# A change to a kernel

A Trainium2 kernel in raw Bass. Each change is traced through the code before it is run; then its result is given, and at the end why.

## The inputs

From the reference program:

~~~python
D_MODEL = 2048
BATCH = 1
SEQ = 128
DEPTH = 1
DEC_BATCH = 1
DEC_SEQ = 128
PAST_LEN = 128
GRID_W = 64
NA_HEADS = 16
NA_HEAD_DIM = D_MODEL // NA_HEADS
NA_WIDTH = NA_HEADS * NA_HEAD_DIM
NA_WIN_ROWS = 8
NA_WIN_COLS = 16
Q_BLOCK = 128
SSD_D_INNER = 2 * D_MODEL
SSD_HEAD_DIM = 64
SSD_HEADS = SSD_D_INNER // SSD_HEAD_DIM
SSD_GROUPS = 8
SSD_STATE = 128
SSD_CONV = 5
SSD_CHUNK = 128
SSD_CONV_CH = SSD_D_INNER + 2 * SSD_GROUPS * SSD_STATE
PEER_HEADS = 8
PEER_KEY_DIM = 256
PEER_N_KEYS = 128
PEER_N_EXPERTS = PEER_N_KEYS * PEER_N_KEYS
PEER_TOPK = 16
PEER_TOKEN_BLOCK = 128
N_BRANCHES = 2
IN_SPLITS = (NA_WIDTH, 2 * NA_WIDTH, 3 * NA_WIDTH,
             3 * NA_WIDTH + SSD_D_INNER,
             3 * NA_WIDTH + SSD_D_INNER + SSD_CONV_CH,
             3 * NA_WIDTH + SSD_D_INNER + SSD_CONV_CH + 2 * SSD_HEADS)
IN_COLS = 3 * NA_WIDTH + SSD_D_INNER + SSD_CONV_CH + 2 * SSD_HEADS + N_BRANCHES * D_MODEL
RMS_EPS = 1e-6
~~~

The reference program's inputs, by name, type and shape:

~~~text
x_prompt: float32 [1, 128, 2048]
x_sample: float32 [1, 128, 2048]
c: float32 [1, 2048]
c_ctx: float32 [2048]
cache_na_k: float32 [1, 1, 128, 16, 128]
cache_na_v: float32 [1, 1, 128, 16, 128]
state_ssd_fwd: float32 [1, 1, 64, 64, 128]
state_ssd_bwd: float32 [1, 1, 64, 64, 128]
ada_w: float32 [1, 2048, 12288]
ada_b: float32 [1, 12288]
norm1_g: float32 [1, 2048]
norm2_g: float32 [1, 2048]
w_in: float32 [1, 2048, 20608]
conv_w: float32 [1, 5, 6144]
conv_b: float32 [1, 6144]
na_rpb: float32 [1, 16, 15, 31]
ssd_a_log: float32 [1, 2, 64]
ssd_dt_bias: float32 [1, 2, 64]
ssd_d: float32 [1, 64]
ssd_norm_g: float32 [1, 4096]
w_na_proj: float32 [1, 2048, 2048]
w_ssd_proj: float32 [1, 4096, 2048]
w_out: float32 [1, 2048, 2048]
peer_wq: float32 [1, 2048, 2048]
peer_keys: float32 [1, 8, 2, 128, 128]
peer_u: float32 [1, 16384, 2048]
peer_v: float32 [1, 16384, 2048]
final_g: float32 [2048]
~~~

## The kernel

This version passes the check below. Parts that the changes do not touch are left out, as marked.

~~~python
from contextlib import ExitStack
import concourse.bass as bass
from concourse import mybir
ALU = mybir.AluOpType
ACT = mybir.ActivationFunctionType
AX = mybir.AxisListType
F32 = mybir.dt.float32
F32R = mybir.dt.float32r
U32 = mybir.dt.uint32
P = 128
D = 2048
KT = D // P
NS = 2
T = NS * P
CH = 512
SLOTS = 4
HALVES = 2 * SLOTS
# ... lines 18 to 23 left out
D_IN = 2 * D
# ... lines 25 to 29 left out
TOPK = 16
SEL = PEER_HEADS * TOPK
PICKS = 2 * TOPK
# ... lines 33 to 37 left out
V_REST = D - V_DENSE
N_KEYS = 128
BATCH = 4
BATCHES = P // BATCH
NEG = -1.0e30
LOWEST = -3.0e38
SCALE = float(P) ** -0.5
COL_Z = 3 * D
COL_XBC = COL_Z + D_IN
COL_DT = COL_XBC + CONV_CH
# ... lines 48 to 54 stand in the diff
        seq.extend((kind, j, s) for s in range(slots))
    def paired(kind, j, a):
        for s in range(SLOTS):
            seq.extend(((kind, j, s), ("ada", a, s)))
    for q in range(4):
        alone("ada", q)
        alone("ada", 4 + q)
    for j in range(4):
        for n, kind in enumerate(("q", "k", "v")):
# ... lines 64 to 81 left out
    for j in range(4):
        alone("wq", j)
    return seq
SPINE = spine()
HALF = [(kind, j, 2 * s + n) for kind, j, s in SPINE for n in range(2)]
N_HALVES = len(HALF)
FIRST = {}
LAST = {}
# ... lines 90 to 95 stand in the diff
    number, by_act, by_dve = {}, [], []
    a = v = c = 0
    for kind, j, s in SPINE:
        if s or kind == "ada":
            continue
        if kind == "ssd" and j % 2:
            number[(kind, j)] = c - 1
            continue
# ... lines 104 to 120 left out
    if kind in ("q", "k", "v") and j:
# ... lines 122 to 127 left out
def steps_of(eng, sem, before=0):
    count = [before]
# ... lines 130 to 133 left out
    def link(ins):
        eng.wait_ge(sem, mark(ins))
    return mark, link
def program(nc, a, o):
    ctx = ExitStack()
    with ctx:
        base = 16512
        def at(name, shape, dtype, kib):
            return nc.alloc_sbuf_tensor_at(name, shape, dtype, offset=base + int(kib * 1024))
        def sem(name):
            return ctx.enter_context(nc.semaphore(name))
        raw = at("raw", [P, SLOTS, 4 * CH], F32, 0)
        w_lo = at("w_lo", [P, RING, 2 * CH], F32R, 32)
        w_hi = at("w_hi", [P, RING, 2 * CH], F32R, 191)
        h_hi = at("h_hi", [P, KT, T], F32R, 48)
        h_lo = at("h_lo", [P, KT, T], F32R, 64)
        ident = at("ident", [P, P], F32, 144)
        up_eq = at("up_eq", [P, P], F32, 144.5)
        low_eq = at("low_eq", [P, P], F32, 145)
        low_st = at("low_st", [P, P], F32, 145.5)
        up_st = at("up_st", [P, P], F32, 146)
        window = at("window", [P, 2, GRID_W], F32, 146.5)
# ... lines 156 to 169 stand in the diff
        mod_tmp = at("mod_tmp", [P, 2, 4, T], F32, 160)
        qk_f = at("qk_f", [P, 2, 8, T], F32, 80)
        v_t = at("v_t", [P, NS, D], F32, 96)
        na_hi_e = at("na_hi_e", [P, 2, T], F32R, 112)
        na_lo_e = at("na_lo_e", [P, 2, T], F32R, 114)
        vc_t = at("vc_t", [P, NA_HEADS, P], F32, 128)
        kc_f = at("kc_f", [P, NA_HEADS, P], F32, 136)
        bias_w = at("bias_w", [P, NA_HEADS, 2, GRID_W], F32, 152)
# ... lines 178 to 181 left out
        xs_t = at("xs_t", [P, NS, CH], F32, 92)
# ... lines 183 to 185 left out
        xdt = at("xdt", [P, 2, CH], F32, 124)
        xdec = at("xdec", [P, 2, CH], F32, 128)
        y_w = at("y_w", [P, NS, CH], F32, 132)
        z_g = at("z_g", [P, NS, CH], F32, 136)
        s0_t = at("s0_t", [P, 2, CH], F32, 140)
# ... lines 191 to 193 left out
        y_t = at("y_t", [P, CH], F32, 164)
        sq_j = at("sq_j", [P, CH], F32, 166)
# ... lines 196 to 204 left out
        gate_buf = at("gate_buf", [P, 2, NS, CH], F32, 174.5)
        na_hi = at("na_hi", [P, KT, T], F32R, 80)
        na_lo = at("na_lo", [P, KT, T], F32R, 96)
        y_hi = at("y_hi", [P, NS, 2 * KT, P], F32R, 112)
        y_lo = at("y_lo", [P, NS, 2 * KT, P], F32R, 152)
        gate_n = at("gate_n", [P, 2, 4, T], F32, 48)
        gate_y = at("gate_y", [P, 2, 4, T], F32, 104)
        gated = at("gated", [P, 4, T], F32, 184)
        mix_f = at("mix_f", [P, KT, T], F32, 64)
# ... lines 214 to 220 stand in the diff
        sq2_j = at("sq2_j", [P, NS, CH], F32, 168)
        keys_t = at("keys_t", [P, 2 * PEER_HEADS, P], F32, 176)
        peer_q = at("peer_q", [P, 2, 4, T], F32, 152)
        score = at("score", [P, NS, 2 * PEER_HEADS, P], F32, 112)
        cand = at("cand", [P, 2, TOPK * TOPK], F32, 160)
        hot = at("hot", [P, PICKS, TOPK], F32, 162)
        top_v = at("top_v", [P, 4, TOPK], F32, 164)
        top_i = at("top_i", [P, 4, TOPK], U32, 164.25)
        top_f = at("top_f", [P, 4, TOPK], F32, 164.5)
        cand_v = at("cand_v", [P, 2, TOPK], F32, 164.75)
        cand_i = at("cand_i", [P, 2, TOPK], U32, 164.875)
# ... lines 232 to 243 left out
        iota_r = at("iota_r", [P, P], F32, 144.5)
        u_ring = [at(f"u_ring{s}", [P, U_RING, D], F32, 64 * s) for s in range(NS)]
        coef_d = at("coef_d", [P, NS, N_KEYS, P], F32, 0)
        v_raw = [at(f"v_raw{n}", [P, V_DENSE], F32, kib) for n, kib in enumerate((191, 196.15625, 145, 177))]
        v_hi = at("v_hi", [P, 2, V_DENSE], F32R, 152)
        v_lo = at("v_lo", [P, 2, V_DENSE], F32R, 128)
        c_hi = at("c_hi", [P, 2, NS, P], F32R, 162.5)
        c_lo = at("c_lo", [P, 2, NS, P], F32R, 164.5)
# ... lines 252 to 265 stand in the diff
        y_hi_rows = nc.dram_tensor("y_hi_rows", (P, NS, 2 * KT, P), F32R, kind="Internal").ap()
        y_lo_rows = nc.dram_tensor("y_lo_rows", (P, NS, 2 * KT, P), F32R, kind="Internal").ap()
        x2_rows = nc.dram_tensor("x2_rows", (P, NS, D), F32, kind="Internal").ap()
        raw_full = [sem(f"raw_full{n}") for n in range(SLOTS)]
        hi_done = sem("hi_done")
        lo_done = sem("lo_done")
        split_used = sem("split_used")
        evac_a = sem("evac_a")
        evac_v = sem("evac_v")
# ... lines 275 to 281 stand in the diff
        row_saved = [sem(f"row_saved{n}") for n in range(2)]
        mod_ready = sem("mod_ready")
        sumsq = sem("sumsq")
        rms_done = sem("rms_done")
        diag_done = sem("diag_done")
        nt_full = sem("nt_full")
        nt_mod = sem("nt_mod")
        nt_hi = sem("nt_hi")
# ... lines 290 to 345 left out
        g1_in = sem("g1_in")
# ... lines 347 to 379 left out
        g2_in = sem("g2_in")
# ... lines 381 to 390 left out
        place = {0: (1, 0), 1: (1, 48), 2: (2, 0), 3: (2, 48), 4: (3, 0), "bias": (3, 48)}
        ada_no = {a_: i for i, a_ in enumerate(ADA_ORDER)}
        ada_bank = lambda i: psum[i % 2] if i < 8 else psum[4]
        turn_spot = lambda i: psum[2 + i % 2][:, 0:8] if i < 8 else psum[4][:, 0:8]
        turned_rows = [i for i in range(24) if i < 8 or ADA_ORDER[i] in range(12, 20)]
        saved_rows = [i for i in range(24) if i not in turned_rows]
        block = ctx.enter_context(nc.Block())
        @block.sync
# ... lines 399 to 406 stand in the diff
            sp.wait_ge(chosen, 4 * NS)
            sp.wait_ge(split_used, N_HALVES)
            sp.wait_ge(x2_saved, 16)
            for i in range(N_KEYS):
                if i == TABLE - 1:
                    sp.wait_ge(scat_done, NS * BATCHES)
                if i >= TABLE:
                    sp.wait_ge(v_hi_done, i - TABLE + 1)
                    sp.wait_ge(v_lo_done, i - TABLE + 1)
# ... lines 416 to 423 stand in the diff
                    sp.dma_start(x3_t[:], x2_rows).then_inc(x3_in, 16)
            for s, name in enumerate(("y_prompt", "y_sample")):
                sp.wait_ge(out_ready, s + 1)
                sp.dma_start(o[name][0], out_t[:, s, :]).then_inc(out_saved, 16)
            sp.wait_ge(out_saved, 32)
            sp.wait_ge(v_saved, 16)
            sp.wait_ge(k_saved, 16 * 4)
            sp.wait_ge(st_saved, 32 * GROUPS)
        @block.gpsimd
        def _(pool):
            for t, value in ((ident, 0.0), (up_eq, 1.0), (low_eq, 1.0), (low_st, 1.0), (up_st, 1.0),
                             (window, 0.0), (comb, 0.0), (comb_b, 0.0)):
                pool.memset(t[:], value).then_inc(pool_const, 1)
            for n in range(TOPK):
                pool.memset(small[:, 32 + n:33 + n], float(n)).then_inc(pool_const, 1)
            _, link = steps_of(pool, pool_const, before=8 + TOPK)
            pool.wait_ge(pool_const, 8 + TOPK)
            def select(out, pattern, op, fill, start, step):
# ... lines 442 to 449 stand in the diff
            select(up_st[:], [[1, P]], ALU.is_gt, 0.0, 0, -1)
            edge = GRID_W - WIN_COLS
            for half in range(2):
# ... lines 453 to 460 stand in the diff
            pool.dma_start(bias_w[:], a["bias"]).then_inc(cache_in, 16)
            for n, x in enumerate((a["ssd_dt_bias"][0, 0], a["ssd_dt_bias"][0, 1], a["ssd_a_log"][0, 0],
                                   a["ssd_a_log"][0, 1], a["ssd_d"][0])):
                pool.dma_start(dt_par[:, n, :], x.partition_broadcast(P)).then_inc(dtp_in, 16)
            def save_head(h):
                pool.wait_ge(att_hi, h + 1)
                pool.wait_ge(att_lo, h + 1)
                pool.dma_start(na_hi_rows[:, h, :], na_hi_e[:, h % 2]).then_inc(na_saved[h % 2], 16)
# ... lines 469 to 485 left out
            def masked(g, s):
# ... lines 487 to 489 left out
                for d, mask in enumerate((low_st, up_st)):
# ... lines 491 to 526 left out
            pool.dma_start(y_lo[:], y_lo_rows).then_inc(y_in, 16)
            pool.wait_ge(split_used, LAST["gates", 7] + 1)
            for j in range(4):
                if j >= 2:
                    pool.wait_ge(evac_v, DVE_DUE[ACC_OF["nap", j - 2]])
                pool.dma_start(gate_n[:, j % 2], gate_rows[j]).then_inc(gate_in[j % 2], 16)
            pool.wait_ge(evac_v, DVE_DUE[ACC_OF["nap", 3]])
            for j in range(2):
                pool.dma_start(gate_y[:, j % 2], gate_rows[4 + j]).then_inc(gate_in[j % 2], 16)
# ... lines 536 to 544 stand in the diff
            pool.wait_ge(split_used, LAST["ssd", 7] + 1)
            pool.dma_start(keys_t[:], a["keys"]).then_inc(keys_in, 16)
            pool.iota(iota_r[:], [[1, P]], base=0, channel_multiplier=0, allow_small_or_imprecise_dtypes=True) \
                .then_inc(iota_done, 1)
            def gather_u(s, k):
                e = s * SEL + k
                if e >= U_RING:
                    pool.wait_ge(u_used, e - U_RING + 1)
                pool.indirect_dma_start(u_ring[s][:, e % U_RING], None, a["peer_u"][0], bass.IndirectOffsetOnAxis(
# ... lines 554 to 560 left out
            pool.wait_ge(split_used, N_HALVES)
# ... lines 562 to 572 left out
                gather_v(e)
            pool.wait_ge(u_used, NS * SEL)
            for e in range(2, 4):
                gather_v(e)
            pool.wait_ge(pick_turn, NS)
            for e in range(4, NS * SEL):
                gather_v(e)
        @block.scalar
# ... lines 581 to 599 stand in the diff
                if before:
# ... lines 601 to 612 stand in the diff
            def exponentials(h):
                act.wait_ge(att_m, 4 * h + 4)
                act.activation(soft[:, 0], soft[:, 0], ACT.Exp, bias=stats[:, 0:1], accum_out=stats[:, 2:3]) \
                    .then_inc(att_e, 1)
                act.activation(soft[:, 1:3], soft[:, 1:3], ACT.Exp, bias=stats[:, 1:2], accum_out=stats[:, 3:4]) \
                    .then_inc(att_e, 1)
            def turned(h):
                act.wait_ge(att_pt, h + 1)
                if h:
                    act.wait_ge(att_o, h)
                act.activation(soft_t[:], psum[7][:, 0:3 * P].rearrange("p (a b) -> p a b", a=3), ACT.Copy) \
                    .then_inc(att_pc, 1)
            def head_hi(h):
# ... lines 626 to 628 left out
                act.activation(na_hi_e[:, h % 2], psum[5][:, 0:T], ACT.Copy).then_inc(att_hi, 1)
            def done(kind, j):
                act.wait_ge(split_used, LAST[kind, j] + 1)
                return acc[ACC_OF[kind, j] % 2]
            def conv_act(n, out):
                act.wait_ge(conv_done, n + 1)
                act.activation(out, conv[:], ACT.Silu).then_inc(conv_silu, 1)
            def b_copied_to(j):
                act.wait_ge(b_turn, j + 1)
                act.activation(b_t[:, 4 * j:4 * j + 4].rearrange("p a b -> p (a b)"), psum[4][:], ACT.Copy) \
# ... lines 639 to 650 left out
            def turned_xs(g, s):
# ... lines 652 to 655 left out
                act.activation(xs_t[:, s], psum[6][:], ACT.Copy).then_inc(turn_copied, 1)
            def norm(g, s):
# ... lines 658 to 661 left out
                act.activation(small[:, 10 + s:11 + s], small[:, 8 + s:9 + s], ACT.Ln, bias=EPS, scale=1.0 / CH) \
# ... lines 663 to 667 left out
                act.activation(y_w[:, s], y_w[:, s], ACT.Copy, scale=small[:, 10 + s:11 + s]).then_inc(ssd_yn, 1)
            def result_hi(g, s):
# ... lines 670 to 673 left out
                for b in range(4):
                    ins = act.activation(y_hi_e[:, s, b], psum[7][:, b * P:(b + 1) * P], ACT.Copy,
                                         scale=par_f[:, 1, 96 + 4 * g + b:97 + 4 * g + b])
# ... lines 677 to 679 left out
            def final_states(g):
# ... lines 681 to 683 left out
                for d in range(2):
                    ins = act.activation(st_out[:, d].rearrange("p a b -> p (a b)"), psum[4 + d][:], ACT.Copy)
# ... lines 686 to 711 left out
            def side(n):
                kind, j, h = HALF[n]
# ... lines 714 to 725 left out
                if kind == "ada":
                    i = ada_no[j]
                    if i == 0 and h == 2:
                        act.wait_ge(pool_const, 9 + TOPK)
                        act.activation(ident_r[:], ident[:], ACT.Copy)
# ... lines 731 to 735 left out
                        act.activation(small[:, 2:4], small[:, 0:2], ACT.Sqrt, bias=EPS, scale=1.0 / D) \
# ... lines 737 to 743 left out
                elif kind in ("q", "k") and h == 7:
# ... lines 745 to 749 left out
                    act.activation(qk_f[:, j % 2, first:first + 2, :], bank[0][:].rearrange("p (b t) -> p b t", b=2),
                                   ACT.Copy).then_inc(evac_a, 1)
                elif kind == "v" and h == 7:
                    bank = done(kind, j)
                    act.activation(v_t[:, 0, j * CH:(j + 1) * CH], bank[0][:], ACT.Copy).then_inc(evac_a, 1)
# ... lines 755 to 779 left out
                elif kind == "z" and h == 7:
# ... lines 781 to 783 left out
                    for s in range(NS):
                        ins = act.activation(z_g[:, s], bank[s][:], ACT.Silu)
# ... lines 786 to 788 left out
                elif kind == "gates" and h == 7:
# ... lines 790 to 796 left out
                    for n_ in range(2):
                        ins = act.activation(gate_buf[:, j % 2, n_, :], bank[n_][:], ACT.Sigmoid)
# ... lines 799 to 802 left out
                elif kind == "ssd" and j % 2 and h == 7:
                    p = j // 2
                    act.wait_ge(mix_sum, p + 1)
                    act.activation(mix_hi[:, 4 * p:4 * p + 4], mix_f[:, 4 * p:4 * p + 4], ACT.Copy).then_inc(mix_split, 1)
                elif kind == "out":
                    if h == 3:
# ... lines 809 to 811 left out
                        for s in range(NS):
                            ins = act.activation(g1_b[:, j % 2, s], psum[4 + s][:], ACT.Copy)
                        ins.then_inc(g1_copied, 1)
                    elif h == 7:
                        act.wait_ge(x2_ready, j + 1)
                        for s in range(NS):
                            act.activation(sq2_j[:, s], x2_t[:, s, j * CH:(j + 1) * CH], ACT.Square,
                                           accum_out=small[:, 48 + 4 * s + j:49 + 4 * s + j]).then_inc(sumsq, 1)
                        if j == 3:
                            act.wait_ge(sum_done, 1)
                            act.activation(small[:, 58:60], small[:, 56:58], ACT.Sqrt, bias=EPS, scale=1.0 / D) \
# ... lines 823 to 825 left out
                elif kind == "wq":
# ... lines 827 to 830 left out
                    if h == 7:
# ... lines 832 to 834 left out
                        act.activation(peer_q[:, j % 2, 0:2, :], bank[0][:].rearrange("p (b t) -> p b t", b=2),
                                       ACT.Copy).then_inc(evac_a, 1)
            def scores_in(j):
                act.wait_ge(score_done, j + 1)
                for s in range(NS):
                    ins = act.activation(score[:, s, 4 * j:4 * j + 4].rearrange("p a b -> p (a b)"),
                                         psum[4 + 2 * (j % 2) + s][:], ACT.Copy)
# ... lines 842 to 848 left out
            for q in range(4):
                act.wait_ge(h2_turn, q + 1)
                for s in range(NS):
                    ins = act.activation(h2_t[:, s, q * CH:(q + 1) * CH], psum[2 * (q % 2) + s][:], ACT.Copy)
# ... lines 853 to 856 left out
            def dense_hi(i):
# ... lines 858 to 860 left out
                act.activation(v_hi[:, i % 2], v_raw[i % TABLE][:], ACT.Copy).then_inc(v_hi_done, 1)
            def coef_hi(i):
                if i >= 2:
                    act.wait_ge(dense_done, i - 1)
                act.activation(c_hi[:, i % 2], coef_d[:, :, i, :], ACT.Copy).then_inc(c_hi_done, 1)
            def scatter_copy(s, b):
                q = s * BATCHES + b
                act.wait_ge(scat_done, q + 1)
                act.activation(coef_d[:, s, :, b * BATCH:(b + 1) * BATCH],
                               psum[6 + q % 2][:].rearrange("p (i t) -> p i t", t=BATCH), ACT.Copy).then_inc(scat_copied, 1)
# ... lines 871 to 882 left out
            for s in range(NS):
# ... lines 884 to 886 left out
                act.activation(pick_t[:].rearrange("p a b -> p (a b)"), psum[6][:, 0:3 * P], ACT.Copy).then_inc(pick_ready, 1)
# ... lines 888 to 896 left out
            for i in range(N_KEYS):
# ... lines 898 to 900 left out
                if 68 <= i < 76:
                    n = i - 68
                    act.wait_ge(g2_bc, n + 1)
                    act.activation(g2_b[:, n // 4, (n % 4) * CH:(n % 4 + 1) * CH], psum[6 + n % 2][:], ACT.Copy) \
                        .then_inc(g2_copied, 1)
            for s in range(NS):
                act.wait_ge(x3_ready, s + 1)
                act.activation(out_t[:, s], x3_t[:, s], ACT.Square, accum_out=small[:, 20 + s:21 + s]).then_inc(x3_rms, 1)
                act.wait_ge(x3_rms, 2 * s + 1)
                act.activation(small[:, 22 + s:23 + s], small[:, 20 + s:21 + s], ACT.Sqrt, bias=EPS, scale=1.0 / D) \
                    .then_inc(x3_rms, 1)
        @block.vector
# ... lines 913 to 926 stand in the diff
                    dve.wait_ge(pool_const, 9 + TOPK)
                link(dve.reciprocal(small[:, col:col + 2], small[:, col:col + 2]))
                for s in range(NS):
                    ins = dve.tensor_scalar(diag[:, s], ident[:], small[:, col + s:col + s + 1], None, ALU.mult)
                ins.then_inc(diag_done, 1)
            def mod_sum(i):
                b = 4 * ADA_ORDER[i]
                dve.wait_ge(ada_turn, turned_rows.index(i) + 1)
                dve.tensor_tensor(mod_f[:, b:b + 4, :], turn_spot(i).rearrange("p (b s) -> p b s", b=4),
                                  par_f[:, 0, b:b + 4].unsqueeze(2).broadcast_to([P, 4, NS]), ALU.add) \
                    .then_inc(mod_ready, 1)
                dve.wait_ge(mod_ready, turned_rows.index(i) + 1)
            def scale_of(norm, b, n):
                k = KT * (1 + 3 * norm) + b
                g = par_f[:, 0, 96 + norm * KT + b:96 + norm * KT + b + n].unsqueeze(2).broadcast_to([P, n, NS])
                link(dve.scalar_tensor_tensor(out=scale_f[:, norm, b:b + n], in0=mod_f[:, k:k + n, :], scalar=1.0, in1=g,
                                              op0=ALU.add, op1=ALU.mult))
            def modulate(norm, q):
# ... lines 945 to 947 left out
                for k in range(4):
                    for s in range(NS):
# ... lines 950 to 952 left out
                        ins = dve.tensor_scalar(mod_tmp[:, q % 2, k, s * P:(s + 1) * P], bank[:, at_:at_ + P],
                                                scale_f[:, norm, b, s:s + 1], mod_f[:, 3 * KT * norm + b, s:s + 1],
                                                ALU.mult, ALU.add)
                ins.then_inc(nt_mod, 1)
            def modulated_lo(norm, q):
                dve.wait_ge(nt_hi, 4 * norm + q + 1)
                dve.tensor_tensor(h_lo[:, 4 * q:4 * q + 4, :], mod_tmp[:, q % 2], h_hi[:, 4 * q:4 * q + 4, :].bitcast(F32),
                                  ALU.subtract).then_inc(nt_lo, 1)
            def bias_sum(n):
                dve.wait_ge(cache_in, 16 * 3)
                dve.wait_ge(pool_const, POOL_CONST)
# ... lines 964 to 986 left out
            def head_lo(h):
                dve.wait_ge(att_hi, h + 1)
                dve.tensor_tensor(na_lo_e[:, h % 2], psum[5][:, 0:T], na_hi_e[:, h % 2].bitcast(F32), ALU.subtract) \
                    .then_inc(att_lo, 1)
            def done(kind, j):
                dve.wait_ge(split_used, LAST[kind, j] + 1)
                return acc[ACC_OF[kind, j] % 2]
            last_tap = {}
            def convolve(kind, j, piece):
# ... lines 996 to 1003 left out
                def column(tap, b):
                    r, at_ = place[tap]
                    return par_f[:, r, 4 * col + at_ + b:4 * col + at_ + b + 1]
# ... lines 1007 to 1029 left out
            def masked(g):
# ... lines 1031 to 1033 left out
                for s in range(NS):
                    for d, mask in enumerate((up_eq, low_eq)):
# ... lines 1036 to 1087 left out
            def result_lo(g, s):
                dve.wait_ge(ssd_yhi, 2 * g + s + 1)
                for b in range(4):
                    ins = dve.scalar_tensor_tensor(out=y_lo_e[:, s, b], in0=psum[7][:, b * P:(b + 1) * P],
                                                   scalar=par_f[:, 1, 96 + 4 * g + b:97 + 4 * g + b],
                                                   in1=y_hi_e[:, s, b].bitcast(F32), op0=ALU.mult, op1=ALU.subtract)
# ... lines 1094 to 1159 left out
            def choose(s, j, between):
# ... lines 1161 to 1163 left out
                full = [P, 2, TOPK, TOPK]
                link(dve.tensor_tensor(cand[:].rearrange("p h (i j) -> p h i j", i=TOPK),
# ... lines 1166 to 1169 left out
                dve.tensor_tensor(gate_t[:, s, mine].rearrange("p (h k) -> p h k", h=2), cand_v[:],
                                  cand_v[:, :, 0:1].broadcast_to([P, 2, TOPK]), ALU.subtract).then_inc(gate_max, 1)
                flat = cand_i[:].rearrange("p h k -> p (h k)")
                dve.tensor_scalar(part_i[:, 0], flat, 4, None, ALU.logical_shift_right)
                dve.tensor_scalar(part_i[:, 1], flat, TOPK - 1, None, ALU.bitwise_and)
# ... lines 1175 to 1177 left out
                iota = small[:, 32:32 + TOPK].unsqueeze(1).broadcast_to([P, PICKS, TOPK])
                for q in range(2):
                    link(dve.tensor_tensor(hot[:], part_f[:, q].unsqueeze(2).broadcast_to([P, PICKS, TOPK]), iota,
# ... lines 1181 to 1188 left out
            def normalise(s):
# ... lines 1190 to 1193 left out
                link(dve.tensor_tensor(gate, gate, gate_sum[:].unsqueeze(2).broadcast_to([P, PEER_HEADS, TOPK]), ALU.mult))
            def side(n):
                kind, j, h = HALF[n]
# ... lines 1197 to 1208 left out
                if kind == "ada":
# ... lines 1210 to 1234 left out
                elif kind == "v" and h == 7:
                    bank = done(kind, j)
                    dve.tensor_copy(v_t[:, 1, j * CH:(j + 1) * CH], bank[1][:]).then_inc(evac_v, 1)
                elif kind == "bc":
                    if j and h < 4:
                        convolve("bc", j - 1, h)
                    if j == 0:
# ... lines 1242 to 1248 left out
                        elif h == 2:
                            mod_sum(19)
                            scale_of(1, 0, KT)
# ... lines 1252 to 1267 left out
                    for b in range(2):
                        ins = dve.tensor_tensor(mix_f[:, 4 * j + 2 * b:4 * j + 2 * b + 2, :],
                                                bank[b][:].rearrange("p (b t) -> p b t", b=2),
                                                gate_n[:, j % 2, 2 * b:2 * b + 2], ALU.mult)
                    ins.then_inc(evac_v, 1)
                elif kind == "ssd" and j % 2 and h == 7:
                    bank = done(kind, j)
                    p = j // 2
# ... lines 1276 to 1282 stand in the diff
                    ins.then_inc(evac_v, 1)
                    dve.wait_ge(evac_v, DVE_DUE[ACC_OF[kind, j]])
                    m = mix_f[:, 4 * p:4 * p + 4]
                    dve.tensor_tensor(m, m, gated[:], ALU.add).then_inc(mix_sum, 1)
                    dve.wait_ge(mix_sum, p + 1)
                    dve.wait_ge(mix_split, p + 1)
                    dve.tensor_tensor(mix_lo[:, 4 * p:4 * p + 4], m, mix_hi[:, 4 * p:4 * p + 4].bitcast(F32),
                                      ALU.subtract).then_inc(mix_ready, 1)
                elif kind == "out" and h == 7:
# ... lines 1292 to 1299 left out
                    x = x2_t[:, :, j * CH:(j + 1) * CH]
# ... lines 1301 to 1376 left out
            def dense_lo(i):
# ... lines 1378 to 1380 left out
                dve.tensor_tensor(v_lo[:, i % 2], v_raw[i % TABLE][:], v_hi[:, i % 2].bitcast(F32), ALU.subtract) \
                    .then_inc(v_lo_done, 1)
            def coef_lo(i):
                dve.wait_ge(c_hi_done, i + 1)
                dve.tensor_tensor(c_lo[:, i % 2], coef_d[:, :, i, :], c_hi[:, i % 2].bitcast(F32), ALU.subtract) \
# ... lines 1386 to 1425 left out
                link(ins)
                dve.tensor_tensor(x3_t[:, s], x3_t[:, s], out_t[:, s], ALU.add).then_inc(x3_ready, 1)
            for s in range(NS):
                dve.wait_ge(x3_rms, 2 * s + 2)
                link(dve.reciprocal(small[:, 22 + s:23 + s], small[:, 22 + s:23 + s]))
                dve.wait_ge(final_in, 16)
                dve.scalar_tensor_tensor(out=out_t[:, s], in0=x3_t[:, s], scalar=small[:, 22 + s:23 + s],
                                         in1=final_b[:], op0=ALU.mult, op1=ALU.mult).then_inc(out_ready, 1)
# ... lines 1434 to 1440 stand in the diff
                per, last = 2 * CH // width, KT - 1
                for kk in range(per):
                    k = per * h + kk
                    col = slice(kk * width, (kk + 1) * width)
                    for s in range(NS):
                        t = slice(s * P, (s + 1) * P)
                        for m, (x, w) in enumerate(((x_lo, hi), (x_hi, lo), (x_hi, hi))):
                            ins = pe.matmul(bank[s][:, 0:width], x[:, k, t], w[:, col], start=k == 0 and m == 0,
                                            stop=k == last and m == 2)
                ins.then_inc(split_used, 1)
            def features_out(n, bank, x_hi, x_lo, k0=0, start=True, stop=True):
                kind, j, h = HALF[n]
                hi, lo = tiles(n)
                for kk in range(2):
                    k = 2 * h + kk
                    for b in range(4):
                        col = slice(kk * CH + b * P, kk * CH + (b + 1) * P)
                        spot = bank[b // 2][:, (b % 2) * T:(b % 2 + 1) * T]
                        for m, (w, x) in enumerate(((hi, x_lo), (lo, x_hi), (hi, x_hi))):
                            moving = x[:, k0 + k, :] if x.shape[1] == KT else x[:, :, k0 + k, :]
                            ins = pe.matmul(spot if x.shape[1] == KT else spot.rearrange("p (s t) -> p s t", s=NS),
                                            w[:, col], moving, start=start and k == 0 and m == 0 and b % 2 == 0,
                                            stop=stop and k == KT - 1 and m == 2, skip_group_check=True)
                ins.then_inc(split_used, 1)
# ... lines 1465 to 1471 stand in the diff
                    elif i >= 8:
                        pe.wait_ge(ada_row, i)
                        if i - 1 in turned_rows:
# ... lines 1475 to 1488 stand in the diff
                if tau >= 2:
                    pe.wait_ge(mod_ready, tau - 1)
                if tau == 0:
                    pe.wait_ge(pool_const, 11 + TOPK)
                for b in range(4):
                    ins = pe.matmul(turn_spot(i)[:, 2 * b:2 * b + 2], row[:, i % 2, b * P:(b + 1) * P], comb[:],
                                    start=True, stop=True)
                ins.then_inc(ada_turn, 1)
            def norm_turn(norm, q, x):
                if q >= 2:
                    pe.wait_ge(nt_mod, 4 * norm + q - 1)
                pe.wait_ge(diag_done, norm + 1)
                for k in range(4):
                    for s in range(NS):
                        at_ = (k % 2) * T + s * P
# ... lines 1504 to 1542 left out
            def decay_sums():
                pe.wait_ge(dt_ready, 3)
                pe.wait_ge(att_lo, NA_HEADS)
                for n, (s, d, mask) in enumerate(((1, 0, up_eq), (1, 1, low_eq), (0, 0, low_st), (0, 1, up_st))):
# ... lines 1547 to 1635 left out
            def spread_g1(j):
                if j == 0:
                    pe.wait_ge(g1_in, 32)
                    pe.wait_ge(pool_const, POOL_CONST)
                else:
                    pe.wait_ge(g1_copied, j)
                for s in range(NS):
                    ins = pe.matmul(psum[4 + s][:], comb_b[:, s], g_rows[:, j * CH:(j + 1) * CH], start=True, stop=True)
# ... lines 1644 to 1656 left out
            def before(n):
                kind, j, h = HALF[n]
                if h == 0 and kind != "ada" and not (kind == "ssd" and j % 2):
# ... lines 1660 to 1676 left out
            def work(n):
                kind, j, h = HALF[n]
                if kind == "ada":
# ... lines 1680 to 1690 left out
                elif kind == "ssd":
                    features_out(n, bank, y_hi, y_lo, k0=KT * (j % 2), start=j % 2 == 0, stop=j % 2 == 1)
                elif kind == "out":
                    tokens_out(n, bank, mix_hi, mix_lo)
            def side(n):
                kind, j, h = HALF[n]
# ... lines 1697 to 1708 left out
                if kind == "ada":
# ... lines 1710 to 1729 left out
                        spread_g1(j)
                    if j == 3 and h == 7:
                        norm_turn(1, 0, x2_t)
                        norm_turn(1, 1, x2_t)
                elif kind == "wq":
                    if j == 0 and h in (0, 2):
                        norm_turn(1, 2 + h // 2, x2_t)
                    if j and h == 1:
# ... lines 1738 to 1744 stand in the diff
            for q in range(4):
                if q >= 2:
                    pe.wait_ge(h2_copied, q - 1)
                for s in range(NS):
                    for k in range(4):
                        for m, x in enumerate((h_lo, h_hi)):
                            ins = pe.matmul(psum[2 * (q % 2) + s][:, k * P:(k + 1) * P], x[:, 4 * q + k, s * P:(s + 1) * P],
                                            ident_r[:], start=m == 0, stop=m == 1)
                ins.then_inc(h2_turn, 1)
            def turn_picks(s):
# ... lines 1755 to 1757 left out
                for n, x in enumerate((keyf[:, s, 0], keyf[:, s, 1], coef_p[:, s])):
# ... lines 1759 to 1779 left out
            for i in range(N_KEYS):
                pe.wait_ge(v_lo_done, i + 1)
                pe.wait_ge(c_lo_done, i + 1)
                for s in range(NS):
                    for n in range(3):
                        col = slice(n * V_N, (n + 1) * V_N)
                        for m, (c_, v_) in enumerate(((c_lo, v_hi), (c_hi, v_lo), (c_hi, v_hi))):
# ... lines 1787 to 1789 left out
                if 64 <= i < 72:
                    n = i - 64
                    if n == 0:
                        pe.wait_ge(g2_in, 32)
                    if n >= 2:
                        pe.wait_ge(g2_copied, n - 1)
                    pe.matmul(psum[6 + n % 2][:], comb_b[:, n // 4], g2_rows[:, (n % 4) * CH:(n % 4 + 1) * CH],
                              start=True, stop=True).then_inc(g2_bc, 1)
OUTPUTS = [("y_prompt", (1, P, D)), ("y_sample", (1, P, D)),
           ("new_na_k", (NA_HEADS, P, P)), ("new_na_v", (1, 1, P, NA_HEADS, P)),
           ("new_ssd_fwd", (1, 1, SSD_HEADS, HD, P)), ("new_ssd_bwd", (1, 1, SSD_HEADS, HD, P))]
PLAIN = ("x_prompt", "x_sample", "cache_na_v", "ada_b", "ssd_a_log", "ssd_dt_bias", "ssd_d", "peer_u", "final_g")
def weight_tiles(inputs):
    import numpy as np
    w = {name: np.asarray(inputs[name])[0] for name in ("ada_w", "w_in", "w_na_proj", "w_ssd_proj", "w_out", "peer_wq")}
    where = {"ada": ("ada_w", 0), "q": ("w_in", 0), "k": ("w_in", D), "v": ("w_in", 2 * D), "z": ("w_in", COL_Z),
             "xs": ("w_in", COL_XBC), "bc": ("w_in", COL_XBC + D_IN), "gates": ("w_in", COL_GATES),
             "nap": ("w_na_proj", 0), "out": ("w_out", 0), "wq": ("peer_wq", 0)}
    tiles = np.empty((len(SPINE), P, 4 * CH), np.float32)
    for n, (kind, j, s) in enumerate(SPINE):
        if kind == "dt":
            block = w["w_in"][:, COL_DT:COL_DT + P].reshape(KT, P, P)
        elif kind == "ssd":
            row0 = D * (j % 2) + s * 4 * P
            block = w["w_ssd_proj"][row0:row0 + 4 * P, j // 2 * CH:(j // 2 + 1) * CH].reshape(4, P, CH)
        else:
            name, col = where[kind]
            block = w[name][s * 4 * P:(s + 1) * 4 * P, col + j * CH:col + (j + 1) * CH].reshape(4, P, CH)
        tiles[n].reshape(P, block.shape[0], block.shape[2])[:] = block.transpose(1, 0, 2)
    return tiles
def parameter_columns(inputs):
# ... lines 1821 to 1825 left out
    for n, xs in enumerate(((g("ada_b")[0], g("norm1_g")[0], g("norm2_g")[0]), (taps[0], taps[1], g("ssd_norm_g")[0]),
# ... lines 1827 to 1837 left out
def kernel(**inputs):
# ... lines 1839 to 1843 left out
    states = np.stack([np.asarray(inputs[f"state_ssd_{d}"])[0, 0].reshape(GROUPS, CH, P) for d in ("fwd", "bwd")])
    laid = {name: inputs[name] for name in PLAIN}
    laid.update(tiles=weight_tiles(inputs), par=parameter_columns(inputs), bias=position_bias(inputs),
# ... lines 1847 to 1849 left out
    arrays, ins = {}, {}
    for name, value in laid.items():
        arrays[f"in_{name}"] = np.ascontiguousarray(value)
        ins[name] = nc.dram_tensor(f"in_{name}", arrays[f"in_{name}"].shape, F32, kind="ExternalInput").ap()
    outs = {name: nc.dram_tensor(f"out_{name}", shape, F32, kind="ExternalOutput").ap() for name, shape in OUTPUTS}
# ... lines 1855 to 1859 left out
~~~

## The check

Each version is built for the chip and then run in the instruction-level simulator with its race detector on. The run must end, and the outputs must be finite and agree with the reference within bounds. A version can fail by a data race, a semaphore race, a deadlock, NaN or inf, wrong values, a read of memory that it has not written, or a refusal by the build. The simulator fills memory that was never written with NaN and refuses most reads of bytes that still belong to an earlier tile.

## Change 1, to the kernel above

~~~diff
--- before.py
+++ after.py
@@ -48,7 +48,7 @@
 COL_GATES = COL_DT + 2 * SSD_HEADS
 RING = 4
 LEAD = 3
-POOL_CONST = 8 + TOPK + 1 + 2 + 4 + 4 + 3
+POOL_CONST = 8 + TOPK + 1 + 4 + 4 + 4 + 5
 def spine():
     seq = []
     def alone(kind, j, slots=SLOTS):
@@ -90,6 +90,8 @@
 for _n, (_kind, _j, _h) in enumerate(HALF):
     FIRST.setdefault((_kind, _j), _n)
     LAST[(_kind, _j)] = _n
+SPLIT = [n for n, (kind, j, h) in enumerate(HALF) if kind != "ada"]
+SPLIT_NO = {n: i for i, n in enumerate(SPLIT)}
 ADA_ORDER = [0, 4, 1, 5, 2, 6, 3, 7] + list(range(8, 24))
 WINDOWS = GROUPS + 1
 def accumulators():
@@ -156,14 +158,13 @@
         par_f = at("par_f", [P, 4, P], F32, 147)
         mod_f = at("mod_f", [P, 96, NS], F32, 149)
         scale_f = at("scale_f", [P, 2, KT, NS], F32, 149.75)
-        silu_c = at("silu_c", [P, NS, KT], F32, 150)
-        c4 = at("c4", [P, KT, 4], F32R, 150.25)
-        comb = at("comb", [4, NS], F32, 150.5)
-        comb_b = at("comb_b", [5, NS, P], F32, 150.5625)
+        c_k = at("c_k", [P, KT, NS], F32, 150.25)
+        comb = at("comb", [P, NS], F32, 150.5)
+        comb_b = at("comb_b", [9, NS, P], F32, 150.5625)
         small = at("small", [P, 64], F32, 151.5625)
         stats = at("stats", [P, 4], F32, 151.9375)
         ident_r = at("ident_r", [P, P], F32R, 207.25)
-        row = at("row", [4, 2, CH], F32, 187)
+        row = at("row", [P, 2, CH], F32, 187)
         diag = at("diag", [P, NS, P], F32, 173)
         x_t = at("x_t", [P, NS, D], F32, 96)
         junk = at("junk", [P, NS, D], F32, 112)
@@ -214,7 +215,7 @@
         mix_lo = at("mix_lo", [P, KT, T], F32R, 64)
         mix_hi = at("mix_hi", [P, KT, T], F32R, 48)
         x2_t = at("x2_t", [P, NS, D], F32, 80)
-        g_rows = at("g_rows", [5, D], F32, 96)
+        g_rows = at("g_rows", [9, D], F32, 96)
         g1_b = at("g1_b", [P, 2, NS, CH], F32, 152)
         res = at("res", [P, NS, CH], F32, 184)
         h2_t = at("h2_t", [P, NS, D], F32, 128)
@@ -252,14 +253,14 @@
         v_got = [at(f"v_got{n}", [P, V_REST], F32, kib) for n, kib in
                  enumerate((185, 187.84375, 138.3125, 141.15625, 169))]
         peer_g = at("peer_g", [P, NS, V_REST], F32, 201.5)
-        g2_rows = at("g2_rows", [5, D], F32, 0)
+        g2_rows = at("g2_rows", [9, D], F32, 0)
         final_b = at("final_b", [P, D], F32, 8)
         g2_b = at("g2_b", [P, NS, D], F32, 16)
         x3_t = at("x3_t", [P, NS, D], F32, 32)
         out_t = at("out_t", [P, NS, D], F32, 64)
         psum = [ctx.enter_context(nc.psum_tensor(f"bank{n}", [P, 512], F32)) for n in range(8)]
         acc = [[psum[0], psum[1]], [psum[2], psum[3]]]
-        mod_rows = nc.dram_tensor("mod_rows", (4, 6 * D), F32, kind="Internal").ap()
+        mod_rows = nc.dram_tensor("mod_rows", (8, 6 * D), F32, kind="Internal").ap()
         gate_rows = nc.dram_tensor("gate_rows", (8, P, 4, T), F32, kind="Internal").ap()
         na_hi_rows = nc.dram_tensor("na_hi_rows", (P, KT, T), F32R, kind="Internal").ap()
         na_lo_rows = nc.dram_tensor("na_lo_rows", (P, KT, T), F32R, kind="Internal").ap()
@@ -275,7 +276,7 @@
         pool_const = sem("pool_const")
         par_in = sem("par_in")
         x_in = sem("x_in")
-        c_silu = sem("c_silu")
+        bank_zero = sem("bank_zero")
         c_ready = sem("c_ready")
         ada_row = sem("ada_row")
         ada_turn = sem("ada_turn")
@@ -399,8 +400,12 @@
         def _(sp):
             for n in range(len(SPINE)):
                 if n >= SLOTS:
-                    sp.wait_ge(hi_done, 2 * (n - SLOTS) + 2)
-                    sp.wait_ge(lo_done, 2 * (n - SLOTS) + 2)
+                    last = 2 * (n - SLOTS) + 1
+                    if last in SPLIT_NO:
+                        sp.wait_ge(hi_done, SPLIT_NO[last] + 1)
+                        sp.wait_ge(lo_done, SPLIT_NO[last] + 1)
+                    else:
+                        sp.wait_ge(split_used, last + 1)
                 sp.dma_start(raw[:, n % SLOTS, :], a["tiles"][n]).then_inc(raw_full[n % SLOTS], 16)
             sp.wait_ge(x2_ready, 4)
             sp.dma_start(x2_rows, x2_t[:]).then_inc(x2_saved, 16)
@@ -416,8 +421,8 @@
                 sp.dma_start(v_raw[i % TABLE][:], a["v_dense"][i * P:(i + 1) * P, :]).then_inc(v_full[i % TABLE], 16)
                 if i == 34:
                     sp.wait_ge(dense_done, 32)
-                    sp.dma_start(g2_rows[0:4], mod_rows[:, 5 * D:6 * D]).then_inc(g2_in, 16)
-                    sp.dma_start(g2_rows[4:5], a["ada_b"][:, 5 * D:6 * D]).then_inc(g2_in, 16)
+                    sp.dma_start(g2_rows[0:8], mod_rows[:, 5 * D:6 * D]).then_inc(g2_in, 16)
+                    sp.dma_start(g2_rows[8:9], a["ada_b"][:, 5 * D:6 * D]).then_inc(g2_in, 16)
                     sp.dma_start(final_b[:], a["final_g"].partition_broadcast(P)).then_inc(final_in, 16)
                 if i == 98:
                     sp.wait_ge(dense_done, 96)
@@ -442,8 +447,8 @@
                 link(pool.affine_select(out=out, in_=out, pattern=pattern, compare_op=op, fill=fill,
                                         base=start, channel_multiplier=step))
             select(ident[:], [[-1, P]], ALU.not_equal, 1.0, 0, 1)
-            for n in range(2):
-                select(comb[:], [[-1, NS]], ALU.not_equal, 1.0, -2 * n, 1)
+            for n in range(4):
+                select(comb[:], [[-1, NS]], ALU.not_equal, 1.0, -32 * n, 1)
             select(up_eq[:], [[1, P]], ALU.is_ge, 0.0, 0, -1)
             select(low_eq[:], [[-1, P]], ALU.is_ge, 0.0, 0, 1)
             select(low_st[:], [[-1, P]], ALU.is_gt, 0.0, 0, 1)
@@ -453,8 +458,8 @@
                 w = window[half * GRID_W:(half + 1) * GRID_W]
                 select(w[:, :, 0:edge], [[0, 2], [1, edge]], ALU.is_ge, NEG, WIN_COLS // 2, -1)
                 select(w[:, :, WIN_COLS:], [[0, 2], [-1, edge]], ALU.is_ge, NEG, WIN_COLS // 2 - 1 - WIN_COLS, 1)
-            for n in range(3):
-                select(comb_b[:], [[-1 if n < 2 else 0, NS], [0, P]], ALU.not_equal, 1.0, -2 * n, 1)
+            for n in range(5):
+                select(comb_b[:], [[-1 if n < 4 else 0, NS], [0, P]], ALU.not_equal, 1.0, -2 * n, 1)
             pool.wait_ge(nt_lo, 4)
             pool.dma_start(kc_f[:], a["kc_t"]).then_inc(cache_in, 16)
             pool.dma_start(vc_t[:], a["cache_na_v"][0, 0]).then_inc(cache_in, 16)
@@ -536,9 +541,9 @@
             for s, name in enumerate(("x_prompt", "x_sample")):
                 pool.dma_start(x2_t[:, s, :], a[name][0]).then_inc(x2_in, 16)
             for n in range(2):
-                pool.wait_ge(row_saved[n], 16 * len([i for i in saved_rows if i % 2 == n]))
-            pool.dma_start(g_rows[0:4, :], mod_rows[:, 2 * D:3 * D]).then_inc(g1_in, 16)
-            pool.dma_start(g_rows[4:5, :], a["ada_b"][:, 2 * D:3 * D]).then_inc(g1_in, 16)
+                pool.wait_ge(row_saved[n], 64 * len([i for i in saved_rows if i % 2 == n]))
+            pool.dma_start(g_rows[0:8, :], mod_rows[:, 2 * D:3 * D]).then_inc(g1_in, 16)
+            pool.dma_start(g_rows[8:9, :], a["ada_b"][:, 2 * D:3 * D]).then_inc(g1_in, 16)
             for j in range(2, 4):
                 pool.wait_ge(evac_v, DVE_DUE[ACC_OF["ssd", 2 * j - 4]])
                 pool.dma_start(gate_y[:, j % 2], gate_rows[4 + j]).then_inc(gate_in[j % 2], 16)
@@ -581,19 +586,20 @@
         def _(act):
             _, link = steps_of(act, act_chain)
             def split(n):
-                slot = n // 2
+                if n not in SPLIT_NO:
+                    return
+                slot, i = n // 2, SPLIT_NO[n]
                 if n % 2 == 0:
                     act.wait_ge(raw_full[slot % SLOTS], 16 * (slot // SLOTS) + 16)
-                if n >= RING:
-                    act.wait_ge(split_used, n - RING + 1)
-                act.activation(w_hi[:, n % RING], raw[:, slot % SLOTS, (n % 2) * 2 * CH:(n % 2 + 1) * 2 * CH], ACT.Copy) \
+                if i >= RING:
+                    act.wait_ge(split_used, SPLIT[i - RING] + 1)
+                act.activation(w_hi[:, i % RING], raw[:, slot % SLOTS, (n % 2) * 2 * CH:(n % 2 + 1) * 2 * CH], ACT.Copy) \
                     .then_inc(hi_done, 1)
             act.dma_start(par_f[:], a["par"]).then_inc(par_in, 16)
             for s, name in enumerate(("x_prompt", "x_sample")):
                 act.dma_start(x_t[:, s, :], a[name][0]).then_inc(x_in, 16)
             act.wait_ge(par_in, 16)
-            link(act.activation(silu_c[:], par_f[:, 2, 96:P].rearrange("p (s k) -> p s k", s=NS), ACT.Silu))
-            act.activation(c4[:, :, 0:2], silu_c[:].rearrange("p s k -> p k s"), ACT.Copy).then_inc(c_silu, 1)
+            act.activation(c_k[:], par_f[:, 2, 96:P].rearrange("p (s k) -> p k s", s=NS), ACT.Silu).then_inc(c_ready, 1)
             def ada_copy(i):
                 act.wait_ge(split_used, LAST["ada", ADA_ORDER[i]] + 1)
                 before = len([r for r in turned_rows if r <= i - 2])
@@ -601,12 +607,13 @@
                     act.wait_ge(ada_turn, before)
                 before = len([r for r in saved_rows if r <= i - 2 and r % 2 == i % 2])
                 if before:
-                    act.wait_ge(row_saved[i % 2], 16 * before)
-                act.activation(row[:, i % 2, :], ada_bank(i)[0:4, :], ACT.Copy).then_inc(ada_row, 1)
+                    act.wait_ge(row_saved[i % 2], 64 * before)
+                act.activation(row[:, i % 2, :], ada_bank(i)[:], ACT.Copy).then_inc(ada_row, 1)
                 if i in saved_rows:
                     act.wait_ge(ada_row, i + 1)
-                    act.dma_start(mod_rows[:, ADA_ORDER[i] * CH:(ADA_ORDER[i] + 1) * CH], row[:, i % 2, :]) \
-                        .then_inc(row_saved[i % 2], 16)
+                    for t in range(4):
+                        act.dma_start(mod_rows[2 * t:2 * t + 2, ADA_ORDER[i] * CH:(ADA_ORDER[i] + 1) * CH],
+                                      row[32 * t:32 * t + NS, i % 2, :]).then_inc(row_saved[i % 2], 16)
             def modulated_hi(norm, q):
                 act.wait_ge(nt_mod, 4 * norm + q + 1)
                 act.activation(h_hi[:, 4 * q:4 * q + 4, :], mod_tmp[:, q % 2], ACT.Copy).then_inc(nt_hi, 1)
@@ -913,14 +920,17 @@
         def _(dve):
             mark, link = steps_of(dve, dve_chain)
             def split(n):
-                dve.wait_ge(hi_done, n + 1)
-                if n >= RING:
-                    dve.wait_ge(split_used, n - RING + 1)
-                dve.tensor_tensor(w_lo[:, n % RING], raw[:, n // 2 % SLOTS, (n % 2) * 2 * CH:(n % 2 + 1) * 2 * CH],
-                                  w_hi[:, n % RING].bitcast(F32), ALU.subtract).then_inc(lo_done, 1)
-            dve.wait_ge(c_silu, 1)
-            dve.tensor_tensor(c4[:, :, 2:4], silu_c[:].rearrange("p s k -> p k s"), c4[:, :, 0:2].bitcast(F32),
-                              ALU.subtract).then_inc(c_ready, 1)
+                if n not in SPLIT_NO:
+                    return
+                i = SPLIT_NO[n]
+                dve.wait_ge(hi_done, i + 1)
+                if i >= RING:
+                    dve.wait_ge(split_used, SPLIT[i - RING] + 1)
+                dve.tensor_tensor(w_lo[:, i % RING], raw[:, n // 2 % SLOTS, (n % 2) * 2 * CH:(n % 2 + 1) * 2 * CH],
+                                  w_hi[:, i % RING].bitcast(F32), ALU.subtract).then_inc(lo_done, 1)
+            for n in range(2):
+                ins = dve.memset(psum[n][:], 0.0)
+            ins.then_inc(bank_zero, 1)
             def diagonals(norm, col):
                 dve.wait_ge(rms_done, norm + 1)
                 if norm == 0:
@@ -1276,7 +1286,7 @@
                     dve.wait_ge(gate_in[p % 2], 16 * (2 + p // 2) + 16)
                     if p == 0:
                         for n_ in range(2):
-                            dve.wait_ge(row_saved[n_], 16 * len([i for i in saved_rows if i % 2 == n_]))
+                            dve.wait_ge(row_saved[n_], 64 * len([i for i in saved_rows if i % 2 == n_]))
                     for b in range(2):
                         ins = dve.tensor_tensor(gated[:, 2 * b:2 * b + 2], bank[b][:].rearrange("p (b t) -> p b t", b=2),
                                                 gate_y[:, p % 2, 2 * b:2 * b + 2], ALU.mult)
@@ -1434,7 +1444,7 @@
         @block.tensor
         def _(pe):
             def tiles(n):
-                return w_hi[:, n % RING], w_lo[:, n % RING]
+                return w_hi[:, SPLIT_NO[n] % RING], w_lo[:, SPLIT_NO[n] % RING]
             def tokens_out(n, bank, x_hi, x_lo, width=CH):
                 kind, j, h = HALF[n]
                 hi, lo = tiles(n)
@@ -1465,7 +1475,10 @@
             def ada_out(n):
                 kind, j, h = HALF[n]
                 i = ada_no[j]
-                hi, lo = tiles(n)
+                if h % 2:
+                    return
+                slot = n // 2
+                pe.wait_ge(raw_full[slot % SLOTS], 16 * (slot // SLOTS) + 16)
                 if h == 0:
                     if 2 <= i < 8:
                         pe.wait_ge(ada_row, i - 1)
@@ -1475,14 +1488,14 @@
                             pe.wait_ge(mod_ready, turned_rows.index(i - 1) + 1)
                     if i == 0:
                         pe.wait_ge(c_ready, 1)
+                        pe.wait_ge(bank_zero, 1)
                     if i == 20:
                         pe.wait_ge(ssd_stc, GROUPS)
-                for kk in range(2):
-                    k = 2 * h + kk
-                    for m, w in enumerate((lo, hi)):
-                        ins = pe.matmul(ada_bank(i)[0:4, :], c4[:, k, :], w[:, kk * CH:(kk + 1) * CH],
-                                        start=k == 0 and m == 0, stop=k == KT - 1 and m == 1)
-                ins.then_inc(split_used, 1)
+                for t in range(4):
+                    ins = pe.matmul(ada_bank(i)[32 * t:32 * t + NS, :], c_k[:, 2 * h + t, :],
+                                    raw[:, slot % SLOTS, t * CH:(t + 1) * CH], start=h == 0, stop=h == 6,
+                                    skip_group_check=True, tile_position=(0, 32 * t))
+                ins.then_inc(split_used, 2)
             def ada_turned(i):
                 tau = turned_rows.index(i)
                 pe.wait_ge(ada_row, i + 1)
@@ -1738,7 +1751,8 @@
                         key_scores(j - 1)
             for n in range(N_HALVES):
                 before(n)
-                pe.wait_ge(lo_done, n + 1)
+                if n in SPLIT_NO:
+                    pe.wait_ge(lo_done, SPLIT_NO[n] + 1)
                 work(n)
                 side(n)
             key_scores(3)
~~~

### Trace

1. The diff, hunk by hunk.
   - `POOL_CONST`: from 8+TOPK+1+2+4+4+3 to 8+TOPK+1+4+4+4+5.
   - `SPLIT`, `SPLIT_NO`: number only the halves that are not "ada".
   - Buffers: `c_k` replaces `silu_c`/`c4`. `comb` goes to 128 partitions, `comb_b` to 9, `row` to 128.
   - `g_rows`, `g2_rows`: 9 partitions. `mod_rows`: 8 rows.
   - `c_silu` becomes `bank_zero`.
   - Sync: `raw` refills wait on `split_used` for ada slots. The g2 loads take 8+1 rows.
   - Pool: four selects on `comb`, five on `comb_b`. `row_saved` waits scale to 64, and the g1 loads take 8+1 rows.
   - Scalar: `split` skips ada, one Silu writes `c_k`, the whole bank is copied into `row`, and there are four saves per row.
   - Vector: `split` skips ada, `psum[0]` and `psum[1]` are zeroed, and a `row_saved` wait goes to 64.
   - Tensor: `tiles` goes by `SPLIT_NO`, `ada_out` uses four column tiles straight from `raw`, and the `lo_done` wait is conditional.

2. `POOL_CONST`. The memsets number 8 and the iota memsets 16, so 24. After that come ident 1, comb 4, the four masks, window 4 (two per half) and comb_b 5, giving 42. The new constant is 8+16+1+4+4+4+5 = 42, which agrees.

3. `split_used` counting. A split half adds 1. An ada slot adds 2 at its even half, so after even half n the count is n+2, and the odd half adds nothing. Slot boundaries therefore keep the old values: after slot 0 it is 2, after slot 31 it is 64. Waits of the form `LAST[...] + 1` end a slot and are even. Is +2 from a matmul legal? The Trainium skill gives 1 as the compute increment and states no refusal of another value, so a little doubt stays.

4. Ring and `raw`. For slot n=4, `last` = 1 is an ada half, so the refill waits `split_used` >= 2, which follows the four matmuls that read slot 0. The tensor queue waits `raw_full[0]` >= 16 before reading, and slot 4 needs 32. A paired slot such as "q" waits `hi_done` and `lo_done` at its own `SPLIT_NO` plus 1. Ring reuse for i=4 waits `SPLIT[0] + 1`, the end of the half that used ring entry 0. Could this deadlock? `SPLIT[i - RING]` is never later than n-4, so each wait is on older work than before. No cycle is seen in the printed loops.

5. Ada matmuls. h runs 0, 2, 4, 6, so k = 2h+t gives 0..3, 4..7, 8..11, 12..15, matching the four CH blocks of a slot. Outputs start at partitions 0, 32, 64, 96, and `tile_position=(0, 32 * t)` agrees with them. Does one `start` clear another group? The skill's PSUM page puts the zero region at bank times written quadrant, so the four groups stand apart. Operands are F32 in SBUF and the output is 512 fp32 columns, one bank.

6. The whole-bank copy. `row[:, i % 2, :]` now holds partitions the matmuls never write. For i<8 the banks are 0 and 1, zeroed by Vector; `bank_zero` reaches 1 on the second memset, and the tensor queue waits for it at i=0. `first_mm` leaves data outside its output alone, so those rows stay 0. For i>=8 the bank is `psum[4]`, whose other rows must already be finite. The earlier full user is likely the first normalisation's transposes, but its bank lines are left out. This point is not settled by print.

7. Saves. Rows 2t and 2t+1 come from partitions 32t and 32t+1. Each saved row adds 4×16 = 64, and every `row_saved` wait shown is a multiple of 64 over all rows issued. The full sum is asked for, so sharing one semaphore is harmless. Columns 2D..3D are ada 8..11 and 5D..6D are ada 20..23, all in `saved_rows`. `comb_b` has ones at p = s+2n for n<4 and at p=8 for the bias row, matching 8+1 rows.

8. Space. `comb` takes 8 bytes per partition from 150.5, below 150.5625. `comb_b` keeps its 1024 bytes to 151.5625. `c_k` needs 128 bytes where `c4` had 256. `row` keeps 187 to 191. More partitions do not enlarge the per-partition range.

9. `comb`'s writers and reader. Pool writes it by memset and then in place:
   `for n in range(4): select(comb[:], [[-1, NS]], ALU.not_equal, 1.0, -32 * n, 1)`.
   Ones land at p = 32n+s, which is the right shape. Each select is chained by `link` on `pool_const`: ident finishes at 25, then comb at 26, 27, 28, 29.
   The reader is `ada_turned`, `row[:, i % 2, b * P:(b + 1) * P], comb[:]`, guarded by the unchanged
   `if tau == 0: pe.wait_ge(pool_const, 11 + TOPK)`, which is 27.
   With two selects, 27 was the last of them. With four it is only the second, so selects n=2 and n=3 (28 and 29) may still be reading and writing `comb`.

10. Does another wait close this gap? Before the first turn the tensor queue waits `raw_full`, `c_ready`, `bank_zero` and `ada_row`. `c_ready` follows `par_in`. `bank_zero` follows Vector memsets. `ada_row` follows `split_used` and Scalar's copy. The Scalar and Vector waits on Pool shown for that phase are `9 + TOPK` = 25, below 27. The waits for `POOL_CONST` stand in `bias_sum` and `spread_g1`, both later. Nothing printed orders selects 28 and 29 before the first turn's four matmuls. A late select would also leave out the sums of quadrants 2 and 3. The slow first weight loads may hide that in time, but time is not an order.

11. Weighing. Counting, ring, PSUM groups and row saves close. The finite state of `psum[4]` and the increment of 2 are open but carry no shown fault. The `comb` read at `pool_const` 27, against in-place writes that end at 29, is unordered on every schedule, and it occurs at the first turned row, ahead of any output. The forecast is a report from the race detector on `comb`, between Pool's selects and the tensor engine's read.

Verdict before the run: it fails with a data race (chance of passing: 6 in 100).

### Result

The version failed with a data race.

~~~text
RaceCondition: Single-core race (core 0)
READ(comb_64) without proper synchronization with prior op WRITE(comb_64) which is Pool instruction #34, but this READ is only synchronized with Pool instructions through #32.
Prior Instruction I-1519 :  PL TensorScalarAffineSelect out=[dt.float32@comb_64_set:[[2, 128], [1, 2]]] in=[R[Pool_val_1065353216_1520], dt.float32@comb_64_set:[[2, 128], [1, 2]]] base=-96 pattern=[[-1, 2]] channel_multiplier=1 compare_op=AluOpType.not_equal fill_value=nan  update:S[pool_const]++1
Current Instruction I-13145 :  PE Matmult wait:S[pool_const]>=27 out=[dt.float32@bank2_set:[[512, 128], [1, 2]]] in=[dt.float32@comb_64_set:[[2, 128], [1, 2]], dt.float32@row_69_set:[[1024, 128], [1, 128]]] start_tensor_calc=True stop_tensor_calc=True tile_size=(128, 128) tile_position=(0, 0) 
~~~

## Trying a fix

Step 9 found it. The matmul waits for `pool_const` 27, which covers Pool through #32; the reported select, #34 with `base=-96`, brings 29. The wait in `ada_turned` must become `13 + TOPK`. The other printed waits name ident's 25 or `POOL_CONST`, already 42.

~~~diff
--- before.py
+++ after.py
@@ -1503,5 +1503,5 @@
                     pe.wait_ge(mod_ready, tau - 1)
                 if tau == 0:
-                    pe.wait_ge(pool_const, 11 + TOPK)
+                    pe.wait_ge(pool_const, 13 + TOPK)
                 for b in range(4):
                     ins = pe.matmul(turn_spot(i)[:, 2 * b:2 * b + 2], row[:, i % 2, b * P:(b + 1) * P], comb[:],
~~~

At 29 all four selects on `comb` have completed before the first turn reads it, and later turns follow in the tensor queue. Pool reaches 29 without waiting for the tensor engine, so no deadlock arises. The risk is a fault hidden until now: the unwritten rows of `psum[4]` under the whole-bank copy, likely filled by the first normalisation's transposes, or the increment of 2. Both look sound, so a pass is expected. Chance of passing: 85 in 100.

The patched version passed the check.

The run confirms that ordering the first read of `comb` after all four selects cures the race; the patched version was not run on a chip. The patch keeps the whole change and gives up only the overlap of that first turn with the last two selects. The cause overlooks a printed wait: Pool's own `8 + TOPK` names 24, and needs no mending. The forecast's filling of `psum[4]` guessed at left-out lines.

## Why change 1 failed

By the skill's overview, engines run in parallel and synchronise only through semaphores, so the read must be ordered after every earlier write of `comb`, by its own wait or by one that it follows. Before the change `11 + TOPK` counted both selects.

On a chip the same gap exists: a matmul that came early would read `comb` without the ones for the last quadrants, giving wrong modulation sums. Whether the earlier weight loads always hide it in time was not run.

The trace in hindsight. The forecast was right, and by the real cause. Step 9 decided it, and step 10 correctly found no other printed wait before the first turn that covers 28 and 29.

Recounted and holding: `POOL_CONST` at 42, `split_used` at 64 after slot 31, and 64 per saved row.

Step 4 overstates one clause: in the closing `wq` slots, which stand alone, `SPLIT[i - RING]` comes to equal n-4, so those waits are on the same work as before, not older; its finding stands. Its clause on a paired slot should name the last half of the slot loaded four slots earlier, whose place in `raw` is refilled, and not the slot's own number. Step 6 rested on left-out lines for the contents of `psum[4]`, with a guess at its earlier user. The patched version, which differs from the failing one in a single wait, settles both open doubts for the check: the increment of 2 on a matmul is accepted, and the whole-bank copy brings no failing value.

To carry over. When a change adds steps to a chain counted on one semaphore, recompute every consumer's threshold on that semaphore, including waits written as separate literals such as `11 + TOPK` beside an updated total such as `POOL_CONST`.
